# A change to a kernel

A Trainium2 kernel in raw Bass. Each change is traced through the code before it is run; then its result is given, and at the end why.

## The inputs

From the reference program:

~~~python
D_MODEL = 1024
BATCH = 1
SEQ = 1024
DEPTH = 1
DEC_BATCH = 8
DEC_SEQ = 4
PAST_LEN = 4096
PAGE_SIZE = 128
HEAD_DIM = 64
N_ATTN_HEADS = 8
N_MLSTM_HEADS = 4
N_HGRN_HEADS = 4
ATTN_WIDTH = N_ATTN_HEADS * HEAD_DIM
MLSTM_WIDTH = N_MLSTM_HEADS * HEAD_DIM
HGRN_WIDTH = N_HGRN_HEADS * HEAD_DIM
MIX_WIDTH = ATTN_WIDTH + MLSTM_WIDTH + HGRN_WIDTH
PROJ_SPLITS = (ATTN_WIDTH, ATTN_WIDTH, ATTN_WIDTH,
               MLSTM_WIDTH, MLSTM_WIDTH, MLSTM_WIDTH, MLSTM_WIDTH, N_MLSTM_HEADS, N_MLSTM_HEADS,
               HGRN_WIDTH, HGRN_WIDTH, HGRN_WIDTH, HGRN_WIDTH)
PROJ_WIDTH = 3 * ATTN_WIDTH + 4 * MLSTM_WIDTH + 2 * N_MLSTM_HEADS + 4 * HGRN_WIDTH
DILATED_PATTERNS = ((128, 1), (512, 4), (2048, 16))
MAX_WINDOW = 2048
QBLOCK = 128
N_REL_BUCKETS = 32
REL_MAX_DISTANCE = 2048
CONV_WIDTH = 4
MLSTM_CHUNK = 64
HGRN_CHUNK = 64
D_FF = 4 * D_MODEL
EPS = 1e-6
NEG_BIG = -1e30
kernel_name = 'hymba_dilated_mlstm_hgrn2_step'
~~~

The reference program's inputs, by name, type and shape:

~~~text
x_prompt: float32 [1, 1024, 1024]
x_sample: float32 [8, 4, 1024]
cache_attn_k: float32 [1, 8, 2048, 8, 64]
cache_attn_v: float32 [1, 8, 2048, 8, 64]
state_mlstm_conv: float32 [1, 8, 3, 512]
state_mlstm_C: float32 [1, 8, 4, 64, 64]
state_mlstm_n: float32 [1, 8, 4, 64]
state_mlstm_m: float32 [1, 8, 4]
state_hgrn_S: float32 [1, 8, 4, 64, 64]
rel_bias: float32 [32, 8]
g_mix: float32 [1, 1024]
w_in: float32 [1, 1024, 3592]
mlstm_gate_b: float32 [1, 2, 4]
mlstm_conv_w: float32 [1, 4, 512]
mlstm_norm_g: float32 [1, 256]
hgrn_lb_raw: float32 [1, 256]
hgrn_norm_g: float32 [1, 256]
w_out: float32 [1, 1024, 1024]
g_ffn: float32 [1, 1024]
w_up: float32 [1, 1024, 4096]
w_down: float32 [1, 4096, 1024]
g_final: float32 [1024]
~~~

## The kernel

This version passes the check below. Parts that the changes do not touch are left out, as marked.

~~~python
from contextlib import ExitStack
import numpy as np
import concourse.bass as bass
from concourse import mybir
ALU = mybir.AluOpType
ACT = mybir.ActivationFunctionType
AX = mybir.AxisListType
F32 = mybir.dt.float32
F32R = mybir.dt.float32r
F16 = mybir.dt.float16
P = 128
D = 1024
KD = D // P
S = 1024
NB, NT = 8, 4
NS = NB * NT
NTOK = S + NS
TG = NTOK // 3
H, E = 8, 64
HM = 4
NCH = S // P
NTILE = NCH + 1
# ... lines 23 to 27 left out
NLEV = 8
UW = 256
TOE = S + P - 1
NKEY = 4 * NFAR + 4 * P + NS
# ... lines 32 to 35 left out
def rows(i):
    return P if i < NCH else NS
def tile_tokens(i):
    return slice(i * P, i * P + rows(i))
def _bucket(dist):
    n = np.asarray(dist).astype(np.int32)
    scaled = np.log(np.maximum(n, 1) / 16) / np.log(2048 / 16)
# ... lines 43 to 101 left out
def program(nc, i_, o_):
    ctx = ExitStack()
    with ctx:
        def sb(name, shape):
            return ctx.enter_context(nc.sbuf_tensor(name, shape, F32))
        def sem(name):
            return ctx.enter_context(nc.semaphore(name))
        PS = ctx.enter_context(nc.psum_tensor("PS", [P, 8, 512], F32))
# ... lines 110 to 161 left out
        XH, XL = (place(n, at, 8448, F32R) for n, at in (("x_high", 30720), ("x_low", 39168)))
# ... lines 163 to 186 left out
        atts = view(R_atts, 0, a=4, s=NS)
# ... lines 188 to 193 left out
        mo = view(R_mo, 0, i=NTILE, n=256)
        hi = view(R_hi, 0, i=NTILE, n=256)
        hg = view(R_hg, 0, i=NTILE, n=256)
        ident = sb("ident", [P, P])
        gmix = sb("gmix", [P, KD])
        gffn = sb("gffn", [P, KD])
        gout = sb("gout", [P, KD])
# ... lines 201 to 205 left out
        stat = sb("stat", [P, 4, 12])
# ... lines 207 to 224 left out
        sumsq_ready, meansq_ready, rms_ready = sem("sumsq_ready"), sem("meansq_ready"), sem("rms_ready")
        xs_ready, xs_transposed = sem("xs_ready"), sem("xs_transposed")
        f_taken, f_high, f_split = sem("half_taken"), sem("half_high"), sem("half_split")
        chunk_high, chunk_split = sem("chunk_high"), sem("chunk_split")
# ... lines 229 to 244 left out
        def half(j, kk):
            return slice(4 * kk, 4 * kk + 4), tile_tokens(j)
        def last_tokens(i):
            return slice(i * P, (i + 1) * P) if i < NCH else slice(NTOK - P, NTOK)
        def product(pe, out, lhs, rhs, n):
            for k in range(n):
                (lh, ll), (rh, rl_) = lhs(k), rhs(k)
                pe.matmul(out, ll, rh, start=(k == 0), stop=False)
                pe.matmul(out, lh, rl_, start=False, stop=False)
                mm = pe.matmul(out, lh, rh, start=False, stop=(k == n - 1))
            return mm
        def product_by_columns(pe, out, terms):
            for n, (lhs, rhs) in enumerate(terms):
                w = rhs.shape[1] // 4
                for j in range(4):
                    mm = pe.matmul(out[32 * j:32 * j + 32], lhs, rhs[:, w * j:w * j + w],
                                   start=(n == 0), stop=(n == len(terms) - 1))
            return mm
# ... lines 263 to 418 left out
        W_CHUNKS = ([("g", None)] + [("t", c + n * P) for c in (MQ, MK, HQ, HF) for n in range(2)] +
# ... lines 420 to 422 left out
        NW = len(W_CHUNKS)
# ... lines 424 to 832 left out
        hrstd = sb("hrstd", [P, 2, NTILE, HM])
# ... lines 834 to 878 left out
        def d1_pe(pe, t):
# ... lines 880 to 901 left out
            def sums():
# ... lines 903 to 912 left out
                for h in (0, 2, 1, 3):
# ... lines 914 to 917 left out
                    else:
                        for b in range(NB):
                            mm = pe.matmul(o, masked_q(qm_flat[h // 2])[0][pt, b, :], Css[pt, b, h // 2, :],
# ... lines 921 to 923 left out
                for h in range(HM):
                    mm = pe.matmul(PS[0:r, 6, h * (E + 1):(h + 1) * (E + 1)], Wm[0:r, h, 0:r], vm[0:r, c, h, :],
                                   start=True, stop=True)
                if c < NCH:
                    for a in range(2):
                        mm = pe.matmul(PS[:, 7, a * 130:(a + 1) * 130],
# ... lines 930 to 932 left out
            def sample_update(a):
# ... lines 934 to 936 left out
                for b in range(NB):
                    mm = pe.matmul(PS[:, 2 + b // 2, (b % 2) * 130:(b % 2 + 1) * 130],
# ... lines 939 to 955 left out
        def d1_dve(dve, t):
            def col(c, g, n):
                return gcol[0:rows(c), c, g, :].unsqueeze(2).to_broadcast([rows(c), HM, n])
            def weights(c):
# ... lines 960 to 971 left out
                if c == NCH:
                    dve.wait_ge(m_kd, c + 1)
                    for h in range(HM):
                        ins = dve.tensor_tensor(kdm[0:NS, :, h, :], kd[0:NS, h, :].unsqueeze(1).to_broadcast([NS, NB, E]),
# ... lines 976 to 981 left out
            def outputs(c):
                r = rows(c)
                dve.wait_ge(g2, c + 1)
                if c < NCH:
                    for a, h2, pt in halves():
                        ins = dve.scalar_tensor_tensor(Cst[pt, a, :], Cst[pt, a, :], glc[pt, a, c:c + 1],
# ... lines 988 to 1035 left out
        X = [view(r, 0, l=NX, a=2, t=P) for r in R_x]
# ... lines 1037 to 1058 left out
        def d2_gps(pool, u):
# ... lines 1060 to 1097 left out
            if u == 4 * NCH - 3:
                pool.wait_ge(h_prod, NTILE)
                pool.wait_ge(h_zero, 1)
                for a in range(2):
                    ins = pool.tensor_copy(masked_q(hqm_flat[a])[1],
# ... lines 1103 to 1134 left out
        def d2_dve(dve, u):
# ... lines 1136 to 1148 left out
            def state(c):
                dve.wait_ge(ho_psum, c + 1)
                for a, h2, pt in halves():
                    ins = dve.scalar_tensor_tensor(Sst[pt, a, :], Sst[pt, a, :], eb[pt, a, c % 3:c % 3 + 1],
# ... lines 1153 to 1167 left out
            if u == 34:
                dve.wait_ge(kl_taken, NTILE)
                dve.wait_ge(ho_psum, NCH)
                dve.tensor_tensor(klm[0:NS], kl[0:NS, :].unsqueeze(1).to_broadcast([NS, NB, 256]),
                                  bmask2.unsqueeze(2).to_broadcast([NS, NB, 256]), ALU.mult).then_inc(h_masked, 1)
            if u >= 7 and u % 4 == 3:
                c = u // 4 - 1
                dve.wait_ge(ho_copied, c + 1)
                dve.tensor_reduce(hstat[0:rows(c), 1, c, :], osq[0:rows(c)], AX.X, ALU.add).then_inc(ho_taken, 1)
            if u == 38:
                for a in range(2):
                    dve.wait_ge(hu_psum, a + 1)
                    for h2 in range(2):
# ... lines 1181 to 1184 left out
                        dve.tensor_tensor(Sss[pt, :, a, :].rearrange("p (x y) e -> p x y e", y=4),
                                          tmpS[pt].rearrange("p (x y) e -> p x y e", y=4), upd, ALU.add).then_inc(h_upd, 1)
        def d2_pe(pe, u):
# ... lines 1188 to 1213 left out
            def apply(j):
# ... lines 1215 to 1230 left out
                if c < NCH:
                    mm = pe.matmul(o, X[c % 3][pt, NLEV - 1, a, 0:r], Sst[pt, a, :], start=False, stop=True)
                else:
                    pe.wait_ge(h_zero, 2)
                    for b in range(NB):
                        mm = pe.matmul(o, masked_q(hqm_flat[a])[0][pt, b, :], Sss[pt, b, a, :], start=False, stop=(b == NB - 1))
                mm.then_inc(inter_done, 1)
            def state(c):
                if c < NCH:
# ... lines 1240 to 1242 left out
                    for a in range(2):
                        mm = pe.matmul(PS[:, 7, 256 + a * P:256 + (a + 1) * P], kl[:, a * P:(a + 1) * P],
                                       hi[:, c, a * P:(a + 1) * P], start=True, stop=True)
                    mm.then_inc(ho_psum, 1)
                else:
                    pe.wait_ge(h_masked, 1)
                    for a in range(2):
                        for b in range(NB):
                            mm = pe.matmul(PS[:, 2 + 2 * a + b // 4, (b % 4) * P:(b % 4 + 1) * P], klm[0:NS, b, a * P:(a + 1) * P],
                                           hi[0:NS, c, a * P:(a + 1) * P], start=True, stop=True)
                        mm.then_inc(hu_psum, 1)
# ... lines 1254 to 1265 left out
        PT = [view(R_pt, n * S, k=NCH, q=P) for n in range(2)]
# ... lines 1267 to 1319 left out
        def phase_c_pe(pe):
            def scores(p):
# ... lines 1322 to 1325 left out
                for c in range(0, nk, 512):
                    for h2 in range(2):
                        part = slice(64 * h2, 64 * h2 + 64)
                        mm = pe.matmul(PS[:, 2 * h2 + c // 512, 0:min(512, nk - c)],
                                       aqk[part, hp, i * P:(i + 1) * P], aqk[part, 4 + hp, c:min(c + 512, nk)],
                                       start=True, stop=True)
                        if c + 512 >= nk:
                            mm.then_inc(s_psum, 1)
# ... lines 1334 to 1339 left out
            for n in range(2):
                mm = pe.matmul(PS[:, 4 + n, 0:NKEY // 2], rexp, keyrows[:, n * (NKEY // 2):(n + 1) * (NKEY // 2)],
                               start=True, stop=True)
            mm.then_inc(bkey_psum, 1)
            pe.wait_ge(bkey_ready, 2)
            for p in range(NP):
# ... lines 1346 to 1363 left out
                for k in range(i + 1):
                    for h2 in range(2):
                        mm = pe.matmul(PS[64 * h2:64 * h2 + 64, 6 + p % 2, 0:P], va[:, k, 2 * hp + h2, 0:E], PT[h2][:, k, :],
                                       start=(k == 0), stop=(k == i))
                mm.then_inc(o_psum, 1)
# ... lines 1369 to 1385 left out
        def phase_c_act(act):
# ... lines 1387 to 1395 left out
            for p in range(NP):
# ... lines 1397 to 1401 left out
                act.activation(mixa[:, hp, i * P:(i + 1) * P], PS[:, 6 + p % 2, 0:P], ACT.Copy).then_inc(o_taken, 1)
# ... lines 1403 to 1409 left out
        def phase_c_dve(dve):
            def biases(p):
# ... lines 1412 to 1419 left out
                for h2 in range(2):
# ... lines 1421 to 1423 left out
                    dve.tensor_tensor_reduce(PB[n % 6][:, 0:nk], scores, (GS[h2][:, 256 - nk:] if hp and i < 2 else G[h2][:, S - nk:]), -1.0, 3e38,
                                             ALU.add, ALU.min, negm[:, n % 6:n % 6 + 1]).then_inc(biased, 1)
# ... lines 1426 to 1434 left out
            for t in range(NT):
                pt = slice(32 * t, 32 * t + 32)
                ins = dve.tensor_copy(rexp[pt, :].rearrange("p (b h t) -> p b h t", b=4, h=H)[:, :, :, t],
                                      ra[pt, :].unsqueeze(1).to_broadcast([32, 4, H]))
            ins.then_inc(rexp_ready, 1)
# ... lines 1440 to 1444 left out
            for n in range(2):
                dve.tensor_tensor(R_bkey[n], PS[:, 4 + n, 0:NKEY // 2], keymask[:, n * (NKEY // 2):(n + 1) * (NKEY // 2)],
                                  ALU.add).then_inc(bkey_ready, 1)
# ... lines 1448 to 1455 left out
            for hp in range(4):
                for h2 in range(2):
                    pt = slice(64 * h2, 64 * h2 + 64)
                    ins = dve.tensor_copy(qblk[pt, hp, :, 2 * hp + h2, :], sample(aqk[pt, hp, :]))
# ... lines 1460 to 1510 left out
        def phase_e_pe(pe):
            for J in range(NJ + 1):
                if J < NJ:
                    g, k = J // NKT, J % NKT
                    for b in range(4):
# ... lines 1516 to 1519 left out
                        for a in range(4):
                            t = pe.transpose(PS[:, b, a * P:(a + 1) * P], cache[4 * g + b][:, k, a * P:(a + 1) * P],
                                             ident[:, :])
                        t.then_inc(kt_psum, 1)
                if J >= 1:
# ... lines 1525 to 1528 left out
                    for a in range(4):
                        for b in range(4):
                            mm = pe.matmul(PS[32 * b:32 * b + 32, bank, at_:at_ + P],
                                           qblk[:, a, 4 * g + b, :, :].rearrange("p h t -> p (h t)"),
                                           ktile[(J - 1) % 2][b][:, a, :], start=(a == 0), stop=(a == 3))
                    if k == NKT - 1:
                        for a in range(4):
                            mm = pe.matmul(PS[:, 5 + 2 * g, 3 * P:3 * P + NS],
                                           qblk[:, a, 4 * g:4 * g + 4, :, :].rearrange("p b h t -> p (b h t)"),
                                           knew[:, a, :], start=(a == 0), stop=(a == 3))
                    mm.then_inc(st_psum, 1)
            for g in range(2):
                pe.wait_ge(p_ready, g + 1)
                pe.wait_ge(st_taken, g + 1)
                for k in range(NKT + 1):
                    if k < NKT:
                        t = pe.transpose(PS[:, 4 + 2 * g + k // 4, (k % 4) * P:(k % 4 + 1) * P], pb[g][:, k * P:(k + 1) * P], ident[:, :])
                    else:
                        t = pe.transpose(PS[0:NS, 5 + 2 * g, 3 * P:4 * P], pb[g][:, k * P:NKEY], ident[:, :])
                t.then_inc(pk_psum, 1)
            for g in range(2):
# ... lines 1550 to 1553 left out
                for k in range(NKT + 1):
                    for b in range(4):
# ... lines 1556 to 1558 left out
                        else:
                            mm = pe.matmul(PS[32 * b:32 * b + 32, g, :], ptk[g][0:NS, k, 32 * b:32 * b + 32], vnew[0:NS, :],
                                           start=False, stop=True)
                mm.then_inc(ov_psum, 1)
                pe.wait_ge(ov_taken, g + 1)
                kt_copied(pe, NJ - 1, 2 + g)
                for a in range(4):
                    t = pe.transpose(PS[:, 2 + g, a * P:(a + 1) * P], eout[g][:, a * P:(a + 1) * P], ident[:, :])
# ... lines 1567 to 1572 left out
        def phase_e_act(act):
# ... lines 1574 to 1577 left out
            for J in range(NJ):
                for b in (0, 2):
                    take_kt(act, lambda o, s: act.activation(o, s, ACT.Copy), J, b)
# ... lines 1581 to 1583 left out
            for g in range(2):
                act.wait_ge(ov_psum, g + 1)
                act.activation(eout[g], PS[:, g, :], ACT.Copy).then_inc(ov_taken, 1)
        def phase_e_dve(dve):
            def scores(g):
                dve.wait_ge(st_psum, NKT * (g + 1))
                link("dve", dve, dve.tensor_copy(bkey[:, NKEY - NS:], bother[:, g, :]))
                dve.tensor_tensor_reduce(pb[g], PS[:, 4 + 2 * g:6 + 2 * g, :].rearrange("p a n -> p (a n)")[:, 0:NKEY], bkey,
                                         -1.0, 3e38, ALU.add, ALU.min, estat[:, g, 3:4]).then_inc(st_taken, 1)
# ... lines 1593 to 1603 left out
            for J in range(NJ):
                for b in (1, 3):
                    take_kt(dve, dve.tensor_copy, J, b)
                if J == 2:
                    dve.wait_ge(e_in, 112)
                    link("dve", dve, dve.tensor_tensor(bother, bother, bkey[:, NKEY - NS:].unsqueeze(1).to_broadcast([P, 2, NS]),
                                                       ALU.add))
# ... lines 1611 to 1618 left out
            for g in range(2):
                dve.wait_ge(eo_psum, g + 1)
                for h2 in range(2):
                    pt = slice(64 * h2, 64 * h2 + 64)
                    for a in range(4):
                        src = PS[pt, 2 + g, a * P:(a + 1) * P].rearrange("p (b h t) -> p b h t", b=4, t=NT)[:, :, 2 * a + h2, :]
                        dve.tensor_copy(atts[pt, a, 16 * g:16 * g + 16].rearrange("p (b t) -> p b t", t=NT), src)
        XH, XL = (view(x, 0, k=KD, t=NTOK) for x in (XH, XL))
        XHf = XH.bitcast(F32)
        x1 = view(R_x1, 0, i=NTILE, n=D)
        WOH = view(R_wo, 0, k=KD, n=D)
        def wo_low(k):
            return R_wo[:, 8192 + k * D:8192 + (k + 1) * D] if k < 4 else R_wo2[:, (k - 4) * D:(k - 3) * D]
        xr = view(R_xr, 0, k=KD, t=NS)
        tmp4, tmp4b = ([view(r, at + n * 512, k=4, t=P) for n in range(2)] for r, at in ((R_x1, NCH * D), (R_row, 0)))
        FB = 256
        NF = FB // P
# ... lines 1636 to 1640 left out
        CHUNKS = [(at(R_wo, k * D), wo_low(k), i_["w_out"][0, k * P:(k + 1) * P, :], at(R_x1, k * D))
                  for k in range(KD)]
        UP_CHUNKS, DOWN_CHUNKS = {}, {}
        for b in range(NBLK):
            UP_CHUNKS[b] = len(CHUNKS)
# ... lines 1646 to 1650 left out
            for f in range(NF):
                high = 2048 * f
                CHUNKS.append((at(R_down, high), at(R_down, high + 1024), wdn[NF * b + f],
# ... lines 1654 to 1657 left out
        def load_chunks(sp, first, last):
            for m in range(first, last):
                b, n = divmod(m - UP_CHUNKS[0], 4)
                if n < 2 and b >= 2:
                    sp.wait_ge(chunk_split, NW + m - 3)
                if n >= 2 and b >= 2:
                    sp.wait_ge(d_psum, ND * (b - 1))
                src = CHUNKS[m][2]
                dst = CHUNKS[m][3] if len(src.shape) == 2 else CHUNKS[m][3].rearrange("p (k n) -> p k n", k=src.shape[1])
                sp.dma_start(dst, src).then_inc(chunk_in[m % 8], 16)
        def chunk_high_part(act, m):
            act.wait_ge(chunk_in[m % 8], 16 * (m // 8 + 1))
            act.activation(CHUNKS[m][0], CHUNKS[m][3], ACT.Copy).then_inc(chunk_high, 1)
        def chunk_low_part(dve, m):
            dve.wait_ge(chunk_high, NW + m + 1)
            dve.tensor_tensor(CHUNKS[m][1], CHUNKS[m][3], CHUNKS[m][0].bitcast(F32), ALU.subtract).then_inc(chunk_split, 1)
        head_ms, head_rms, f_scaled, f_psum = sem("head_ms"), sem("head_rms"), sem("f_scaled"), sem("f_psum")
        PARTS = ((slice(0, P), slice(0, NCH)), (slice(0, NS), slice(NCH, NTILE)))
        def phase_f1_sync(sp):
            for i in range(NCH):
                sp.wait_ge(chunk_split, NW + i + 1)
# ... lines 1679 to 1756 stand in the diff
        token_psum = sem("token_psum")
# ... lines 1758 to 1794 stand in the diff
                    act.wait_ge(x1_ready, min(2 * i + 2, 2 * NCH + 1))
                    if i >= 2:
                        act.wait_ge(xs2_T, 2 * (i - 1))
                    n = D if i < NCH else 256
                    act.activation(xs2[i % 2][:, 0:n], x1[:, i, 0:n], ACT.Square, accum_out=stat[:, 0, i:i + 1]).then_inc(sumsq_ready, 1)
                    act.wait_ge(meansq_ready, NTILE + i + 1)
# ... lines 1801 to 1813 stand in the diff
                if i == NCH:
                    dve.wait_ge(token_psum, 1)
                dve.tensor_scalar(stat[:, 1, i:i + 1], sumsq, 1.0 / D, EPS,
                                  ALU.mult, ALU.add).then_inc(meansq_ready, 1)
                dve.wait_ge(rms_ready, NTILE + i + 1)
                link("dve", dve, dve.reciprocal(stat[:, 3, i:i + 1], stat[:, 2, i:i + 1]))
                dve.tensor_scalar(xs2[i % 2][:, 0:n], x1[:, i, 0:n], stat[:, 3, i:i + 1], None,
                                  ALU.mult).then_inc(xs2_ready, 1)
            dve.wait_ge(x1_in, 16 * NCH)
            for i in range(NTILE + 2):
# ... lines 1824 to 1843 stand in the diff
                            src, gain, dst = PS[:, kk, 0:P], gffn[:, kk::2], tmp4b[kk][:, :, P - NS:]
                        r = rows(j)
# ... lines 1846 to 1857 stand in the diff
        UHf = UH.bitcast(F32)
        u_pos = [R_upos[:, n * TG:(n + 1) * TG] for n in range(2)]
        u_sq = [R_usq[:, n * TG:(n + 1) * TG] for n in range(2)]
        grow, sqj3 = R_row, R_junk
        NU = 3 * NF
        ur, ur_ready = view(R_ur, 0, f=NF, t=NS), sem("ur_ready")
        u_psum, u_relu, u_squared, u_high, u_split = (sem("u_psum"), sem("u_relu"), sem("u_squared"), sem("u_high"),
                                                      sem("u_split"))
        d_taken = sem("d_taken")
# ... lines 1867 to 1872 stand in the diff
                             i_["g_final"][256 * j:256 * j + 256].rearrange("(o d) -> o d", o=1).to_broadcast([NS, 256])).then_inc(x1_in, 16)
            load_chunks(sp, DOWN_CHUNKS[0], len(CHUNKS))
            for i in range(NTILE):
                sp.wait_ge(y_ready, i + 1)
                if i < NCH:
                    sp.dma_start(o_["y_p"][0, i * P:(i + 1) * P, :], x1[:, i, :]).then_inc(y_stored, 16)
                else:
                    for j in range(4):
# ... lines 1881 to 1897 stand in the diff
                    pe.wait_ge(u_split, (b + 1) * NU - 3 + (ts.stop - 1) // TG + 1)
                    if i == NCH:
                        j = b * ND + 2 * i
                        pe.wait_ge(d_taken, j - 3)
                        pe.wait_ge(ur_ready, NF * (b + 1))
                        product_by_columns(pe, PS[:, 4 + j % 4, 0:256], [(ur[:, f], R_raw[2 * (b % 2) + f]) for f in range(NF)])\
                            .then_inc(d_psum, 1)
                        continue
                    for n in range(2):
                        j = b * ND + 2 * i + n
                        if j >= 4:
                            pe.wait_ge(d_taken, j - 3)
                        ns = slice(n * 512, (n + 1) * 512)
                        product(pe, PS[:, 4 + j % 4, :], lambda f: (UH[:, f, ts], UL[:, f, ts]),
                                lambda f: (down_w[:, f, 0, ns], down_w[:, f, 1, ns]), NF).then_inc(d_psum, 1)
            pe.wait_ge(sumsq_ready, 3 * NTILE)
            pe.matmul(PS[:, 0, 0:1], token_sum, stat[:, 0, NCH:NTILE], start=True, stop=True).then_inc(token_psum, 1)
        def phase_g_act(act):
            for b in range(NBLK):
# ... lines 1917 to 1924 stand in the diff
                    act.activation(u_sq[U % 2], u_pos[U % 2], ACT.Square).then_inc(u_squared, 1)
                    act.wait_ge(u_squared, U + 1)
                    act.activation(UH[:, f, g * TG:(g + 1) * TG], u_sq[U % 2], ACT.Copy).then_inc(u_high, 1)
                    if g == 2:
                        act.activation(ur[:, f], u_sq[U % 2][:, TG - NS:TG], ACT.Copy).then_inc(ur_ready, 1)
                    if u in UP_AT:
                        chunk_high_part(act, DOWN_CHUNKS[b] + UP_AT[u])
                if b + 1 < NBLK:
                    for c in range(2):
                        chunk_high_part(act, UP_CHUNKS[b + 1] + c)
            act.wait_ge(u_psum, NU * NBLK)
            for i in range(NTILE):
                act.wait_ge(d_taken, min((NBLK - 1) * ND + 2 * i + 2, NBLK * ND))
                n = D if i < NCH else 256
                act.activation(sqj3[:, 0:n], x1[:, i, 0:n], ACT.Square, accum_out=stat[:, 0, i:i + 1]).then_inc(sumsq_ready, 1)
                act.wait_ge(meansq_ready, 2 * NTILE + i + 1)
                act.activation(stat[:, 2, i:i + 1], stat[:, 1, i:i + 1], ACT.Sqrt).then_inc(rms_ready, 1)
        def phase_g_dve(dve):
            def final(i):
                dve.wait_ge(sumsq_ready, 2 * NTILE + i + 1)
                if i == NCH:
                    dve.wait_ge(token_psum, 2)
                dve.tensor_scalar(stat[:, 1, i:i + 1], stat[:, 0, i:i + 1] if i < NCH else PS[:, 0, 0:1], 1.0 / D, EPS,
                                  ALU.mult, ALU.add).then_inc(meansq_ready, 1)
                dve.wait_ge(rms_ready, 2 * NTILE + i + 1)
                link("dve", dve, dve.reciprocal(stat[:, 3, i:i + 1], stat[:, 2, i:i + 1]))
# ... lines 1951 to 1957 stand in the diff
            dve.wait_ge(x1_in, 16 * 18)
            for b in range(NBLK):
                for u in range(NU):
                    U = b * NU + u
# ... lines 1962 to 1968 stand in the diff
                        chunk_low_part(dve, DOWN_CHUNKS[b] + UP_AT[u - 1])
                piece_low(b * NU + NU - 1)
                for m in range(ND):
                    i, n = m // 2, m % 2
                    j = b * ND + m
                    dve.wait_ge(d_psum, j + 1)
                    part, w = (x1[:, i, n * 512:(n + 1) * 512], 512) if i < NCH else (x1s, 256)
                    dve.tensor_tensor(part, part, PS[:, 4 + j % 4, 0:w], ALU.add).then_inc(d_taken, 1)
                    if b + 1 < NBLK and m in DOWN_AT:
                        chunk_low_part(dve, UP_CHUNKS[b + 1] + DOWN_AT[m])
                    if b == NBLK - 1 and i and (n or i == NCH):
                        final(i - 1)
            final(NTILE - 1)
        PHASES = {
            "sync": [phase_a_sync, phase_b_sync, phase_c_sync, phase_e_sync, phase_f1_sync, phase_f2_sync, phase_g_sync],
            "gps": [phase_a_gps, phase_b_gps, None, None, phase_f1_gps, None, None],
            "act": [phase_a_act, phase_b_act, phase_c_act, phase_e_act, phase_f1_act, phase_f2_act, phase_g_act],
            "dve": [phase_a_dve, phase_b_dve, phase_c_dve, phase_e_dve, phase_f1_dve, phase_f2_dve, phase_g_dve],
            "pe": [phase_a_pe, phase_b_pe, phase_c_pe, phase_e_pe, phase_f1_pe, phase_f2_pe, phase_g_pe],
        }
        def run(eng, name):
# ... lines 1990 to 1996 stand in the diff
            run(sp, "sync")
        @block.gpsimd
        def _(pool):
            run(pool, "gps")
        @block.scalar
        def _(act):
            run(act, "act")
        @block.vector
        def _(dve):
            run(dve, "dve")
# ... lines 2007 to 2033 left out
~~~

## The check

Each version is built for the chip and then run in the instruction-level simulator with its race detector on. The run must end, and the outputs must be finite and agree with the reference within bounds. A version can fail by a data race, a semaphore race, a deadlock, NaN or inf, wrong values, a read of memory that it has not written, or a refusal by the build. The simulator fills memory that was never written with NaN and refuses most reads of bytes that still belong to an earlier tile.

## Change 1, to the kernel above

~~~diff
--- before.py
+++ after.py
@@ -1679,78 +1679,132 @@
                 sp.dma_start(x1[:, i, :], i_["x_prompt"][0, i * P:(i + 1) * P, :]).then_inc(x1_in, 16)
         def attended(j):
             return mixa[:, :, tile_tokens(j)] if j < NCH else atts
+        def after_f1(n):
+            return 2 * NTILE + n
+        def mix_order(j, kk):
+            return after_f1((2 * kk + j if j < 2 else 2 * j + kk) + 1)
         def phase_f1_act(act):
+            def mix_high(j, kk):
+                ks, ts = half(j, kk)
+                if kk:
+                    act.wait_ge(f_taken, after_f1(j + 1))
+                act.activation(XH[:, ks, ts], tmp4[j % 2] if kk else attended(j), ACT.Copy).then_inc(f_high, 1)
             for n, (pt, cs) in enumerate(PARTS):
                 act.wait_ge(head_ms, n + 1)
                 act.activation(hrstd[pt, :, cs, :], hstat[pt, :, cs, :], ACT.Sqrt).then_inc(head_rms, 1)
-            for j in range(NTILE):
-                if j < KD:
-                    chunk_high_part(act, j)
-                ks, ts = half(j, 0)
-                act.activation(XH[:, ks, ts], attended(j), ACT.Copy).then_inc(f_high, 1)
-            for j in range(NTILE):
-                ks, ts = half(j, 1)
-                act.wait_ge(f_taken, 2 * NTILE + j + 1)
-                act.activation(XH[:, ks, ts], tmp4[j % 2] if j < NCH else xr[:, 4:8], ACT.Copy).then_inc(f_high, 1)
+            for m in range(KD):
+                chunk_high_part(act, m)
+                if m < 2:
+                    mix_high(m, 0)
+                if m in (3, 5):
+                    mix_high(m // 2 - 1, 1)
+            for j in range(2, NCH):
+                for kk in range(2):
+                    mix_high(j, kk)
         def phase_f1_gps(pool):
-            for j in range(NTILE):
-                ks, ts = half(j, 0)
-                pool.wait_ge(f_high, 2 * NTILE + j + 1)
-                pool.tensor_tensor(XL[:, ks, ts], attended(j), XHf[:, ks, ts], ALU.subtract)
-            for j in range(NTILE):
-                ks, ts = half(j, 1)
-                pool.wait_ge(f_high, 3 * NTILE + j + 1)
-                pool.tensor_tensor(XL[:, ks, ts], tmp4[j % 2] if j < NCH else xr[:, 4:8], XHf[:, ks, ts], ALU.subtract)\
+            def mix_low(j, kk):
+                ks, ts = half(j, kk)
+                pool.wait_ge(f_high, mix_order(j, kk))
+                pool.tensor_tensor(XL[:, ks, ts], tmp4[j % 2] if kk else attended(j), XHf[:, ks, ts], ALU.subtract)\
                     .then_inc(f_split, 1)
+            for kk in range(2):
+                for j in range(2):
+                    mix_low(j, kk)
+            for j in range(2, NCH):
+                for kk in range(2):
+                    mix_low(j, kk)
         def phase_f1_dve(dve):
+            def scaled(i):
+                r = rows(i)
+                for w in range(2):
+                    part = (mo, hg)[w][0:r, i, :].rearrange("p (h e) -> p h e", e=E)
+                    ins = dve.tensor_tensor(part, part, hrstd[0:r, w, i, :].unsqueeze(2).to_broadcast([r, HM, E]), ALU.mult)
+                ins.then_inc(f_scaled, 1)
+            def with_gain(j):
+                dve.wait_ge(f_psum, j + 1)
+                if 2 <= j < NCH:
+                    dve.wait_ge(f_split, mix_order(j - 2, 1))
+                dst = tmp4[j % 2] if j < NCH else xr[:, 4:8]
+                dve.tensor_tensor(dst, PS[:, j % 2, :].rearrange("p (k t) -> p k t", t=P)[:, :, 0:rows(j)],
+                                  gout[:, 4:8].unsqueeze(2).to_broadcast([P, 4, rows(j)]), ALU.mult).then_inc(f_taken, 1)
             for pt, cs in PARTS:
                 dve.tensor_scalar(hstat[pt, :, cs, :], hstat[pt, :, cs, :], 1.0 / E, EPS, ALU.mult, ALU.add)\
                    .then_inc(head_ms, 1)
-            dve.tensor_copy(xr[:, 0:4], atts)
             for n, (pt, cs) in enumerate(PARTS):
                 dve.wait_ge(head_rms, n + 1)
                 link("dve", dve, dve.reciprocal(hrstd[pt, :, cs, :], hrstd[pt, :, cs, :]))
-            for i in range(NTILE + 2):
-                if i < NTILE:
-                    r = rows(i)
-                    for w in range(2):
-                        part = (mo, hg)[w][0:r, i, :].rearrange("p (h e) -> p h e", e=E)
-                        ins = dve.tensor_tensor(part, part, hrstd[0:r, w, i, :].unsqueeze(2).to_broadcast([r, HM, E]), ALU.mult)
-                    ins.then_inc(f_scaled, 1)
-                if i == 1:
-                    for m in range(KD):
-                        chunk_low_part(dve, m)
-                if i >= 2:
-                    j = i - 2
-                    dve.wait_ge(f_psum, j + 1)
-                    if j >= 2:
-                        dve.wait_ge(f_split, 2 * NTILE + j - 1)
-                    dve.tensor_tensor(tmp4[j % 2][:, :, 0:P] if j < NCH else xr[:, 4:8], PS[:, j % 2, :].rearrange("p (k t) -> p k t", t=P)[:, :, 0:rows(j)],
-                                      gout[:, 4:8].unsqueeze(2).to_broadcast([P, 4, rows(j)]), ALU.mult).then_inc(f_taken, 1)
+            scaled(0)
+            scaled(1)
+            chunk_low_part(dve, 0)
+            chunk_low_part(dve, 1)
+            with_gain(0)
+            chunk_low_part(dve, 2)
+            with_gain(1)
+            chunk_low_part(dve, 3)
+            scaled(2)
+            chunk_low_part(dve, 4)
+            scaled(3)
+            chunk_low_part(dve, 5)
+            chunk_low_part(dve, 6)
+            with_gain(2)
+            chunk_low_part(dve, 7)
+            with_gain(3)
+            for i in (4, 6):
+                scaled(i)
+                scaled(i + 1)
+                with_gain(i)
+                with_gain(i + 1)
+            scaled(NCH)
+            dve.tensor_copy(xr[:, 0:4], atts)
+            with_gain(NCH)
+        def f1_transposed(pe, i):
+            r = rows(i)
+            pe.wait_ge(f_scaled, i + 1)
+            if i >= 2:
+                pe.wait_ge(f_taken, after_f1(i - 1))
+            for k in range(4):
+                t = pe.transpose(PS[:, i % 2, k * P:k * P + r], (mo, hg)[k // 2][0:r, i, k % 2 * P:(k % 2 + 1) * P],
+                                 ident[0:r, 0:r])
+            t.then_inc(f_psum, 1)
         def phase_f1_pe(pe):
-            for i in range(NTILE):
-                r = rows(i)
-                pe.wait_ge(f_scaled, i + 1)
-                if i >= 2:
-                    pe.wait_ge(f_taken, 2 * NTILE + i - 1)
-                for k in range(4):
-                    t = pe.transpose(PS[:, i % 2, k * P:k * P + r], (mo, hg)[k // 2][0:r, i, k % 2 * P:(k % 2 + 1) * P],
-                                     ident[0:r, 0:r])
-                t.then_inc(f_psum, 1)
-                if i in (3, 6):
-                    output_projection(pe, i // 3 - 1)
+            f1_transposed(pe, 0)
+            f1_transposed(pe, 1)
+            for k in range(KD):
+                if k % 4 == 0:
+                    pe.wait_ge(f_split, mix_order(1, k // 4))
+                if k in (5, 6):
+                    f1_transposed(pe, k - 3)
+                pe.wait_ge(chunk_split, NW + k + 1)
+                for i in range(2):
+                    for n in range(2):
+                        projection_step(pe, i, n, k)
+            f1_transposed(pe, 4)
+            f1_transposed(pe, 5)
+            output_projection(pe, 2)
+        def op_bank(i, n):
+            return {0: 4, 1: 6, 2: 2}.get(i, 4 + 2 * ((i + 1) % 2)) + n
+        def projection_step(pe, i, n, k):
+            ts, ns = tile_tokens(i), slice(n * 512, (n + 1) * 512)
+            out = PS[:, op_bank(i, n), :]
+            pe.matmul(out, XL[:, k, ts], WOH[:, k, ns], start=(k == 0), stop=False)
+            pe.matmul(out, XH[:, k, ts], wo_low(k)[:, ns], start=False, stop=False)
+            mm = pe.matmul(out, XH[:, k, ts], WOH[:, k, ns], start=False, stop=(k == KD - 1))
+            if k == KD - 1:
+                mm.then_inc(op_psum, 1)
         def output_projection(pe, i):
-            pe.wait_ge(chunk_split, NW + KD)
-            pe.wait_ge(f_split, 2 * NTILE + i + 1)
-            ts = tile_tokens(i)
             if i == NCH:
-                product_by_columns(pe, PS[:, 4, 0:256], [(xr[:, k], w.bitcast(F32)) for k in range(KD) for w in (WOH[:, k], wo_low(k))])\
+                pe.wait_ge(f_taken, after_f1(NTILE))
+                product_by_columns(pe, PS[:, op_bank(i, 0), 0:256],
+                                   [(xr[:, k], w.bitcast(F32)) for k in range(KD) for w in (WOH[:, k], wo_low(k))])\
                     .then_inc(op_psum, 1)
                 return
+            pe.wait_ge(f_split, mix_order(i if i < 4 else NCH - 1, 1))
             for n in range(2):
-                ns = slice(n * 512, (n + 1) * 512)
-                product(pe, PS[:, 4 + 2 * (i % 2) + n, :], lambda k: (XH[:, k, ts], XL[:, k, ts]),
-                        lambda k: (WOH[:, k, ns], wo_low(k)[:, ns]), KD).then_inc(op_psum, 1)
+                for k in range(KD):
+                    projection_step(pe, i, n, k)
+                if i == 2 and n == 0:
+                    for j in range(6, NTILE):
+                        f1_transposed(pe, j)
         xs2 = [R_xs2[:, n * D:(n + 1) * D] for n in range(2)]
         x1_in = sem("x1_in")
         x1s, g_sample, token_sum = x1[:, NCH, 0:256], x1[:, NCH, 256:512], x1[:, NCH, 512:640]
@@ -1758,37 +1812,54 @@
         op_psum, x1_ready, xs2_ready, xs2_T = sem("op_psum"), sem("x1_ready"), sem("xs2_ready"), sem("xs2_T")
         def phase_f2_sync(sp):
             sp.wait_ge(x1_in, 16 * NCH)
-            sp.wait_ge(op_psum, 6)
+            sp.wait_ge(op_psum, 10)
+            load_chunks(sp, UP_CHUNKS[0], UP_CHUNKS[0] + 2)
             sp.dma_start(token_sum, const("c_token_sum")).then_inc(x1_in, 16)
             for j in range(4):
                 sp.dma_start(x1s[32 * j:32 * j + 32], i_["x_sample"].rearrange("b t d -> (b t) d")[:, 256 * j:256 * j + 256])\
                   .then_inc(x1_in, 16)
-            load_chunks(sp, UP_CHUNKS[0], UP_CHUNKS[0] + 2)
+        F2 = 2 * NTILE + 2 * NCH
+        norm_split = sem("norm_split")
         def phase_f2_pe(pe):
-            pe.wait_ge(f_taken, 3 * NTILE)
-            pe.wait_ge(f_split, 3 * NTILE)
-            for i in range(2, NTILE + 2):
-                if i < NTILE:
+            def project(i):
+                if i < 5:
+                    pe.wait_ge(x1_ready, 2 * (i - 2))
+                else:
                     pe.wait_ge(x1_ready, 2 * (i - 1))
-                    output_projection(pe, i)
-                if i >= 2:
-                    j = i - 2
-                    pe.wait_ge(xs2_ready, j + 1)
-                    if j >= 2:
-                        pe.wait_ge(f_taken, 3 * NTILE + 2 * (j - 1))
-                    if j == NCH:
-                        for kk in range(2):
-                            pe.transpose(PS[:, kk, 0:P], xs2[0][:, kk * P:(kk + 1) * P], ident[:, :]).then_inc(xs2_T, 1)
-                        continue
-                    for k in range(KD):
-                        t = pe.transpose(PS[:, 2 * (j % 2) + k // 4, (k % 4) * P:(k % 4 + 1) * P],
-                                         xs2[j % 2][:, k * P:(k + 1) * P], ident[:, :])
-                        if k % 4 == 3:
-                            t.then_inc(xs2_T, 1)
-                if i == NCH:
-                    pe.wait_ge(x1_in, 16 * 13)
-                    pe.wait_ge(sumsq_ready, 2 * NTILE)
-                    pe.matmul(PS[:, 7, 0:1], token_sum, stat[:, 0, i:i + 1], start=True, stop=True).then_inc(token_psum, 1)
+                output_projection(pe, i)
+            def normalised_transposed(j):
+                pe.wait_ge(xs2_ready, j + 1)
+                if j < 2:
+                    pe.wait_ge(f_taken, 3 * NTILE)
+                    pe.wait_ge(x1_ready, 6 * j)
+                else:
+                    pe.wait_ge(f_taken, 3 * NTILE + 2 * (j - 1))
+                if j == NCH:
+                    for kk in range(2):
+                        pe.transpose(PS[:, kk, 0:P], xs2[0][:, kk * P:(kk + 1) * P], ident[:, :]).then_inc(xs2_T, 1)
+                    return
+                for k in range(KD):
+                    t = pe.transpose(PS[:, 2 * (j % 2) + k // 4, (k % 4) * P:(k % 4 + 1) * P],
+                                     xs2[j % 2][:, k * P:(k + 1) * P], ident[:, :])
+                    if k % 4 == 3:
+                        t.then_inc(xs2_T, 1)
+            project(3)
+            normalised_transposed(0)
+            project(4)
+            normalised_transposed(1)
+            project(5)
+            normalised_transposed(2)
+            normalised_transposed(3)
+            for i in (6, 7, 8):
+                project(i)
+                normalised_transposed(i - 2)
+            hidden_piece(pe, 0, 0)
+            pe.wait_ge(x1_in, 16 * 13)
+            pe.wait_ge(sumsq_ready, 2 * NTILE)
+            pe.matmul(PS[:, 7, 0:1], token_sum, stat[:, 0, NCH:NTILE], start=True, stop=True).then_inc(token_psum, 1)
+            normalised_transposed(NCH - 1)
+            hidden_piece(pe, 0, 1)
+            normalised_transposed(NCH)
         def phase_f2_act(act):
             for i in range(NTILE + 2):
                 if i < NTILE:
@@ -1801,13 +1872,13 @@
                     act.activation(stat[:, 2, i:i + 1], stat[:, 1, i:i + 1], ACT.Sqrt).then_inc(rms_ready, 1)
                 if i >= 2:
                     j = i - 2
-                    act.wait_ge(op_psum, min(2 * (j + 2), 2 * NCH + 1))
+                    act.wait_ge(op_psum, min(2 * (j + 1), 2 * NCH + 1))
                     for kk in range(2):
                         act.wait_ge(f_taken, 3 * NTILE + 2 * j + kk + 1)
                         ks, ts = half(j, kk) if j < NCH else (slice(kk, KD, 2), tile_tokens(j))
                         act.activation(XH[:, ks, ts], tmp4b[kk][:, :, P - rows(j):], ACT.Copy).then_inc(f_high, 1)
-                    if j in (2, 5):
-                        chunk_high_part(act, UP_CHUNKS[0] + j // 3)
+                    if j in (3, 5):
+                        chunk_high_part(act, UP_CHUNKS[0] + j // 4)
         def phase_f2_dve(dve):
             def normalise(i, sumsq, n):
                 dve.wait_ge(sumsq_ready, NTILE + i + 1)
@@ -1824,20 +1895,20 @@
                 if i == NCH:
                     dve.wait_ge(x1_in, 16 * 13)
                     dve.wait_ge(op_psum, 2 * NCH + 1)
-                    dve.tensor_tensor(x1s, x1s, PS[:, 4, 0:256], ALU.add).then_inc(x1_ready, 1)
+                    dve.tensor_tensor(x1s, x1s, PS[:, op_bank(i, 0), 0:256], ALU.add).then_inc(x1_ready, 1)
                     normalise(i, PS[:, 7, 0:1], 256)
                 if i < NCH:
                     for n in range(2):
                         dve.wait_ge(op_psum, 2 * i + n + 1)
                         part = x1[:, i, n * 512:(n + 1) * 512]
-                        dve.tensor_tensor(part, part, PS[:, 4 + 2 * (i % 2) + n, :], ALU.add).then_inc(x1_ready, 1)
+                        dve.tensor_tensor(part, part, PS[:, op_bank(i, n), :], ALU.add).then_inc(x1_ready, 1)
                     normalise(i, stat[:, 0, i:i + 1], D)
                 if i >= 2:
                     j = i - 2
                     for kk in range(2):
                         dve.wait_ge(xs2_T, 2 * j + kk + 1)
                         if j:
-                            dve.wait_ge(f_split, 3 * NTILE + 2 * j - 1 + kk)
+                            dve.wait_ge(norm_split, 2 * j - 1 + kk)
                         if j < NCH:
                             src, gain, dst = PS[:, 2 * (j % 2) + kk, :], gffn[:, 4 * kk:4 * kk + 4], tmp4b[kk]
                         else:
@@ -1846,12 +1917,12 @@
                         dve.tensor_tensor(dst, src.rearrange("p (k t) -> p k t", t=r), gain.unsqueeze(2).to_broadcast([P, 4, r]),
                                           ALU.mult).then_inc(f_taken, 1)
                     for kk in range(2):
-                        dve.wait_ge(f_high, 4 * NTILE + 2 * j + kk + 1)
+                        dve.wait_ge(f_high, F2 + 2 * j + kk + 1)
                         ks, ts = half(j, kk) if j < NCH else (slice(kk, KD, 2), tile_tokens(j))
                         dve.tensor_tensor(XL[:, ks, ts], tmp4b[kk][:, :, P - rows(j):], XHf[:, ks, ts], ALU.subtract)\
-                           .then_inc(f_split, 1)
-                    if j in (2, 5):
-                        chunk_low_part(dve, UP_CHUNKS[0] + j // 3)
+                           .then_inc(norm_split, 1)
+                    if j in (3, 5):
+                        chunk_low_part(dve, UP_CHUNKS[0] + j // 4)
         up_w = [view(r, 0, c=2, s=2, k=4, n=FB) for r in R_up]
         down_w = view(R_down, 0, f=NF, s=2, d=D)
         UH, UL = (view(R_u, n * NF * NTOK, f=NF, t=NTOK) for n in range(2))
@@ -1867,6 +1938,8 @@
         y_ready, y_stored = sem("y_ready"), sem("y_stored")
         UP_AT, DOWN_AT = {0: 0, 2: 1}, {3: 0, 9: 1}
         def phase_g_sync(sp):
+            sp.wait_ge(op_psum, 2 * NCH + 1)
+            sp.wait_ge(norm_split, 2 * NTILE)
             sp.dma_start(grow, i_["g_final"].rearrange("(o d) -> o d", o=1).to_broadcast([P, D])).then_inc(x1_in, 16)
             for j in range(4):
                 sp.dma_start(g_sample[32 * j:32 * j + 32],
@@ -1881,17 +1954,31 @@
                         sp.dma_start(o_["y_s"].rearrange("b t d -> (b t) d")[:, 256 * j:256 * j + 256],
                                      x1s[32 * j:32 * j + 32]).then_inc(y_stored, 16)
             sp.wait_ge(y_stored, 16 * (NCH + 4))
+        def piece(U):
+            u = U % NU
+            return (u % NF, u // NF) if U < NU else (u // 3, u % 3)
+        def u_bank(U):
+            return U + 4 if U < 2 else U % 4
+        def hidden_piece(pe, b, u):
+            U = b * NU + u
+            f, g = piece(U)
+            if U < 2:
+                pe.wait_ge(chunk_split, NW + UP_CHUNKS[0] + 2)
+                pe.wait_ge(x1_ready, 2 * NCH)
+            if U < NU:
+                pe.wait_ge(norm_split, (6, 12, 2 * NTILE)[g])
+            if 2 <= U < NU:
+                pe.wait_ge(f_taken, 3 * NTILE + 13 + U)
+            if U >= 4:
+                pe.wait_ge(u_relu, U - 3)
+            fs, ts = slice(f * P, (f + 1) * P), slice(g * TG, (g + 1) * TG)
+            product(pe, PS[:, u_bank(U), 0:TG], lambda k: (up_w[b % 2][:, k // 4, 0, k % 4, fs], up_w[b % 2][:, k // 4, 1, k % 4, fs]),
+                    lambda k: (XH[:, k, ts], XL[:, k, ts]), KD).then_inc(u_psum, 1)
         def phase_g_pe(pe):
             for b in range(NBLK):
                 pe.wait_ge(chunk_split, NW + UP_CHUNKS[b] + 2)
-                for u in range(NU):
-                    f, g = u // 3, u % 3
-                    U = b * NU + u
-                    if U >= 4:
-                        pe.wait_ge(u_relu, U - 3)
-                    fs, ts = slice(f * P, (f + 1) * P), slice(g * TG, (g + 1) * TG)
-                    product(pe, PS[:, U % 4, 0:TG], lambda k: (up_w[b % 2][:, k // 4, 0, k % 4, fs], up_w[b % 2][:, k // 4, 1, k % 4, fs]),
-                            lambda k: (XH[:, k, ts], XL[:, k, ts]), KD).then_inc(u_psum, 1)
+                for u in range(0 if b else 2, NU):
+                    hidden_piece(pe, b, u)
                 pe.wait_ge(chunk_split, NW + DOWN_CHUNKS[b] + NF)
                 for i in range(NTILE):
                     ts = tile_tokens(i)
@@ -1917,8 +2004,8 @@
                 if b:
                     act.wait_ge(d_psum, ND * b)
                 for u in range(NU):
-                    f, g = u // 3, u % 3
                     U = b * NU + u
+                    f, g = piece(U)
                     act.wait_ge(u_relu, U + 1)
                     if U >= 2:
                         act.wait_ge(u_split, U - 1)
@@ -1951,7 +2038,7 @@
                 y, gain = (x1[:, i, :], grow) if i < NCH else (x1s, g_sample)
                 dve.scalar_tensor_tensor(y, y, stat[:, 3, i:i + 1], gain, ALU.mult, ALU.mult).then_inc(y_ready, 1)
             def piece_low(U):
-                f, g = U % NU // 3, U % 3
+                f, g = piece(U)
                 dve.wait_ge(u_high, U + 1)
                 dve.tensor_tensor(UL[:, f, g * TG:(g + 1) * TG], u_sq[U % 2], UHf[:, f, g * TG:(g + 1) * TG],
                                   ALU.subtract).then_inc(u_split, 1)
@@ -1962,7 +2049,7 @@
                     dve.wait_ge(u_psum, U + 1)
                     if U >= 2:
                         dve.wait_ge(u_squared, U - 1)
-                    dve.tensor_scalar(u_pos[U % 2], PS[:, U % 4, 0:TG], 0.0, None, ALU.max).then_inc(u_relu, 1)
+                    dve.tensor_scalar(u_pos[U % 2], PS[:, u_bank(U), 0:TG], 0.0, None, ALU.max).then_inc(u_relu, 1)
                     if u:
                         piece_low(U - 1)
                     if u - 1 in UP_AT:
@@ -1990,7 +2077,7 @@
             for n, f in enumerate(PHASES[name]):
                 if f is not None:
                     f(eng)
-                if n != 4:
+                if n not in (4, 5):
                     barrier(eng, name)
         @block.sync
         def _(sp):
~~~

### Trace

1. The hunks in order.
- f1 act/gps: XH and XL halves in a new order; `f_high`, `f_split`, `tmp4`; the sample tile is dropped.
- f1 dve: `scaled`, `with_gain` and `chunk_low_part` interleaved; the `xr` copy moves late.
- f1 pe: projections 0 and 1 step by k, with transposes between; `op_bank`.
- f2 sync: `op_psum` 10, UP chunks loaded first.
- f2 pe: new order, hidden pieces 0 and 1 hoisted.
- f2 act/dve: `op_psum` thresholds, `norm_split`, `F2`, chunks at j 3 and 5.
- g: sync waits, `piece`, `u_bank`, `hidden_piece`.
- run: the barrier after phase 5 goes.

2. Counts. NTILE=9, NCH=8, NF=2, NU=6, TG=352. `mix_order` gives 18 plus (0,0)=1, (1,0)=2, (0,1)=3, (1,1)=4, (2,0)=5, (2,1)=6, up to (7,1)=16. Act emits m=0, 1 for kk=0; m=3 gives 3//2-1=0, m=5 gives 1, then pairs. Pool has the same order. Both end at 34, and `F2`=18+16=34, so the DVE wait `F2 + 2 * j + kk + 1` is exact.

3. Can f1 deadlock? DVE: scaled 0,1; low 0,1; gain 0 (`f_psum` 1 from PE's first transpose). Act highs 0, 1, 2, 3 need no gain; then `mix_high(0, 1)` waits `f_taken` 19, set by gain 0. Low 4 needs high 4, behind that wait; gain 0 precedes it. Low 6 needs high 6, behind `mix_high(1, 1)` at 20; gain 1 precedes it. Gain 2 needs `f_psum` 3, from PE at k=5. Reaching k=5 takes chunks 0 to 4, and transpose 2 takes `f_scaled` 3; all are issued earlier. At k=6 transpose 3 needs chunk 5, `f_scaled` 4 and `f_taken` 20. Low 7 follows gain 2, gain 3 has its transpose, and k=7 then proceeds.

4. Tail of f1. Transposes 4 and 5 need `f_taken` 21 and 22 (gains 2, 3) and scaled 5, 6. `output_projection(2)` needs `f_split` 24, from gain 2. Transposes 6, 7, 8 need `f_taken` 23, 24, 25; gain 6 supplies 25 and needs only transpose 6 and split 28. `scaled(8)` follows gain 7, which needs transpose 7. No cycle.

5. Does a `tmp4` write meet a reader? Gain j waits `mix_order(j - 2, 1)`, Pool's read of the same half; Pool waited on act's read. Gain 8 goes to `xr[:, 4:8]`. PE waits `after_f1(NTILE)`=27 for `xr`. The `xr[:, 0:4]` copy has no increment of its own, but sits before gain 8 on the Vector queue. The Trainium skill's VectorE page has the next op not start until the pipe empties, yet warns that this drain is no visibility fence for a reader right behind. Here the reader is behind the semaphore of a later Vector op, after a wait on `f_psum`; the page says one intervening op removes staleness. Closed.

6. PSUM. `op_bank`: tiles 0:4,5; 1:6,7; 2:2,3; 3:4,5; 4:6,7; 5:4,5; 6:6,7; 7:4,5; 8:6. f1 transposes use 0 and 1. The interleaved groups of step k sit in four different banks, so no start flag clears another group's bits (the Trainium skill's PSUM page: a zero region is one bank). Reuse: project 3 waits `x1_ready` 2 (tile 0 read), 4 waits 4, 5 waits 8, 6 waits 10, 7 waits 12, 8 waits 14. Each is the prior owner's count.

7. Normalised transposes. j=0 in banks 0,1 waits `f_taken` 27. j=1 in 2,3 waits `x1_ready` 6, tile 2 read. j=2 waits 29, j=8 waits 41, after j=6 left banks 0,1. Closed.

8. f2 cycle check. Act square 2 needs `xs2_T` 2, after project 3, which needs only tile 0. Square 3 needs 4, after project 4. Square 4 needs 6: project 5 waits `x1_ready` 8, given before normalise 3. Middle: transpose 4 needs `xs2_ready` 5 and `f_taken` 33, from DVE i=4, j=2. Square 8 needs 14 from transpose 6, before the hoisted piece. `hidden_piece(0,0)` needs `chunk_split` NW+10: DVE gives the tenth at i=7, j=5, before i=8. `x1_ready` 16 and `norm_split` 6 are earlier too. `token_psum` then frees normalise 8. Transpose 7 needs `f_taken` 39, j=5. Transpose 8 needs `xs2_ready` 9 and 41. Closed.

9. XH overwritten early? Act's threshold is now `2 * (j + 1)`, exactly the projections of tile j. DVE writes XL after that act copy. `norm_split` 2j-1+kk protects `tmp4b[kk]`, as low part j-1, kk is number 2(j-1)+kk+1. Closed.

10. The sample DMA overwrites the `tmp4` region. `op_psum` 10 means project 4 finished, and that waited `mix_order(7, 1)`=34, the last Pool read. `x1_in` reaches 13x16 here.

11. Hidden pieces. For b=0 the order is (f,g): 00,10,01,11,02,12. Group 0 ends at token 351, tile 2, norm 6; group 1 at 703, tile 5, norm 12; group 2 needs 18. Banks: U=0,1 in 4,5, last read for tile 7, covered by `x1_ready` 16. U=2,3 in banks 2,3 wait `f_taken` 42,43, the two halves of j=7. U=4,5 in 0,1 wait 44,45, from j=8. U=6 in bank 2 waits `u_relu` 3. The token sum goes to bank 7, free since tile 6.

12. Does the down product see complete U? The wait is 3+g+1: 4, 5, 6. The new order completes group 0 at 2, group 1 at 4, group 2 at 6. It also implies `u_relu` 4, so banks 4 and 5 are free for j=0,1. Act, `piece_low` and PE all use `piece(U)`; `ur` is filled at U=4,5, `ur_ready` 2. Later blocks reduce to the old formula.

13. Barrier after f2 gone. Sync waits `op_psum` 17 and `norm_split` 18 before writing `grow` over `tmp4b`; the latter follows every act and DVE f2 access and the transposes of `xs2`. PE passed its `x1_in` 208 wait before `token_psum`, hence before this. DVE waits `x1_in` 288 before writing `u_pos`; act follows `u_relu`. Down chunks wait for DMAs issued after the same point. All five engine lists skip the barrier alike.

14. Weaker order found: DVE and act can enter f2 while Pool still reads `mixa` for tile 7, since gain 8 needs no late `f_split`. Act then writes `xs2[0]`. Whether `R_xs2` shares bytes with `mixa` stands in lines left out; in the printed lines they have different names. The same holds for `R_row`.

15. Operands: Pool still touches SBUF only, matmuls keep dtypes, `norm_split` is one more semaphore. `hidden_piece` is a closure defined before `run`.

16. Forecast: counts, banks and orders agree, so a pass is likely. The riskiest new access is the hoisted hidden piece in bank 4 beside the unfinished normalisation, closed by `pe.wait_ge(x1_ready, 2 * NCH)` and `pe.wait_ge(norm_split, (6, 12, 2 * NTILE)[g])`. The residual risk is a race through an unseen overlay, as in step 14.

Verdict before the run: it passes the check (chance of passing: 80 in 100).

### Result

The version passed the check. It also gave the right result on a Trainium2 chip.

## Why change 1 passed

A near version failed with a semaphore race:

~~~text
SemaphoreRace: DVE (I-4689) increments semaphore 112:half_split from 34 to 35 and is not ordered after PE (I-11750)'s wait for it >= 34, which can be met by Pool (I-1032) (incremented it to 31), Pool (I-1034) (incremented it to 32), Pool (I-1036) (incremented it to 33), Pool (I-1038) (incremented it to 34) and also by Pool (I-1032) (incremented it to 31), Pool (I-1034) (incremented it to 32), Pool (I-1036) (incremented it to 33) and this update: on hardware the wait may pass after either.
~~~

From that version to this one:

~~~diff
--- before.py
+++ after.py
@@ -1820,4 +1820,5 @@
                   .then_inc(x1_in, 16)
         F2 = 2 * NTILE + 2 * NCH
+        norm_split = sem("norm_split")
         def phase_f2_pe(pe):
             def project(i):
@@ -1908,5 +1909,5 @@
                         dve.wait_ge(xs2_T, 2 * j + kk + 1)
                         if j:
-                            dve.wait_ge(f_split, F2 + 2 * j - 1 + kk)
+                            dve.wait_ge(norm_split, 2 * j - 1 + kk)
                         if j < NCH:
                             src, gain, dst = PS[:, 2 * (j % 2) + kk, :], gffn[:, 4 * kk:4 * kk + 4], tmp4b[kk]
@@ -1920,5 +1921,5 @@
                         ks, ts = half(j, kk) if j < NCH else (slice(kk, KD, 2), tile_tokens(j))
                         dve.tensor_tensor(XL[:, ks, ts], tmp4b[kk][:, :, P - rows(j):], XHf[:, ks, ts], ALU.subtract)\
-                           .then_inc(f_split, 1)
+                           .then_inc(norm_split, 1)
                     if j in (3, 5):
                         chunk_low_part(dve, UP_CHUNKS[0] + j // 4)
@@ -1939,5 +1940,5 @@
         def phase_g_sync(sp):
             sp.wait_ge(op_psum, 2 * NCH + 1)
-            sp.wait_ge(f_split, F2 + 2 * NTILE)
+            sp.wait_ge(norm_split, 2 * NTILE)
             sp.dma_start(grow, i_["g_final"].rearrange("(o d) -> o d", o=1).to_broadcast([P, D])).then_inc(x1_in, 16)
             for j in range(4):
@@ -1966,5 +1967,7 @@
                 pe.wait_ge(x1_ready, 2 * NCH)
             if U < NU:
-                pe.wait_ge(f_split, F2 + (6, 12, 2 * NTILE)[g])
+                pe.wait_ge(norm_split, (6, 12, 2 * NTILE)[g])
+            if 2 <= U < NU:
+                pe.wait_ge(f_taken, 3 * NTILE + 13 + U)
             if U >= 4:
                 pe.wait_ge(u_relu, U - 3)
~~~

The easiest place to break was the count that says Pool has finished its low halves. Pool takes `f_split` to 34, `output_projection` waits for `mix_order(NCH - 1, 1)` = 34 on tiles 4 to 7, and the Vector engine begins normalised low halves while those projections are still to come. Its j = 0 low part needs `xs2_T` from `normalised_transposed(0)`, which PE issues before `project(4)`; `project(3)` waits only for 26.

In the near version that low part also incremented `f_split`. The message names the DVE update from 34 to 35 beside Pool's last four. With Pool at 33, the DVE update could meet the wait for 34. The PE wait is likely the one in `project(4)`, since the message gives only an id.

Here `.then_inc(norm_split, 1)` gives those increments their own semaphore, and its three readers follow. The rule comes from the message: no increment outside those meant may be able to meet a wait.

The same edit adds `pe.wait_ge(f_taken, 3 * NTILE + 13 + U)`. Without it, U = 2 and 3 would enter banks 2 and 3 after low count 12 (j = 5), with j = 7 possibly unread: likely a second fault, not run.

The trace in hindsight. The forecast was right. Step 11 decided the bank question: `f_taken` 42 and 43 are the two reads of j = 7 in banks 2 and 3, and 44 and 45 those of j = 8 in banks 0 and 1. Steps 2, 9 and 10 have the right counts (34, 2j-1+kk, `op_psum` 10), but no step asked which engine's increments could meet the wait for 34; step 15 only says "`norm_split` is one more semaphore". So the pass was reached without closing the risk the near version shows. Step 14 rested on left-out lines about `R_xs2` and `mixa`; the simulator pass reports no race there, and the right result on the chip is consistent with it.

To carry over. When a change lets one engine start the next phase while another still has increments to make on a shared semaphore, list every increment that could meet each pending wait, and check that the late engine's waits cannot be met by the early one. When pieces are hoisted into banks of the previous phase, recount the last read of each bank.
